# A change to a kernel

A Trainium2 kernel in raw Bass. Each change is traced through the code before it is run; then its result is given, and at the end why.

## The inputs

From the reference program:

~~~python
D_MODEL = 1024
BATCH = 1
SEQ = 256
DEPTH = 1
HEAD_DIM = 128
N_HEADS_MOBA = 8
N_HEADS_GDN = 8
MOBA_WIDTH = N_HEADS_MOBA * HEAD_DIM
GDN_WIDTH = N_HEADS_GDN * HEAD_DIM
MOBA_BLOCK = 256
MOBA_TOPK = 3
MOBA_Q_CHUNK = 32
GDN_CHUNK = 64
CONV_WIDTH = 4
ROPE_THETA = 10000.0
D_FF = -(-8 * D_MODEL // (3 * 256)) * 256
PLE_DIM = 256
EPS = 1e-6
IN_SIZES = (MOBA_WIDTH, MOBA_WIDTH, MOBA_WIDTH, 3 * GDN_WIDTH, GDN_WIDTH,
            N_HEADS_GDN, N_HEADS_GDN, D_MODEL, D_MODEL)
IN_SPLITS = tuple(int(s) for s in np.cumsum(IN_SIZES)[:-1])
IN_WIDTH = int(sum(IN_SIZES))
MEM_LEN = 256
DA_HEADS = 4
DA_QK_DIM = 64
DA_V_DIM = 2 * DA_QK_DIM
DA_WIDTH = DA_HEADS * DA_V_DIM
QK_WIDTH = DA_HEADS * 2 * DA_QK_DIM
POOL_WINDOWS = (2, 4, 8, 16)
POOL_GROUPS = len(POOL_WINDOWS)
POOL_WIDTH = D_MODEL - DA_WIDTH
POOL_GROUP_DIM = POOL_WIDTH // POOL_GROUPS
MIX_WIDTH = DA_WIDTH + POOL_WIDTH
IN_WIDTH_2 = 2 * QK_WIDTH + DA_WIDTH + POOL_WIDTH
ROPE_THETA_2 = 500000.0
def setup_inputs(seed=0):
    out = dict(first_inputs(seed))
    for name, value in second_inputs(seed + 1).items():
        if name != "x":
            out[name + "_2"] = value
    return out
def setup_inputs(seed=0):
    import zlib
    import numpy as np
    out = dict(_drawn_inputs(seed))
    spreads = {}
    factors = {'g_mix_pre_2': 4.329,
     'lambda_q1_2': 8.0,
     'lambda_k1_2': 4.389,
     'lambda_q2_2': 3.741,
     'lambda_k2_2': 2.784,
     'g_subln_2': 8.0,
     'g_mix_post_2': 5.521,
     'g_x_pre_2': 6.352,
     'g_mem_2': 4.304,
     'g_x_post_2': 19.439,
     'g_ffn_pre_2': 12.866,
     'g_ffn_post_2': 31.523}
    for name, (base, spread) in spreads.items():
        noise = np.random.default_rng([zlib.crc32(name.encode()), seed]).standard_normal(out[name].shape)
        drawn = base * np.exp(spread * noise) if base else spread * noise
        out[name] = __import__('jax').numpy.asarray(drawn.astype(out[name].dtype))
    for name, factor in factors.items():
        out[name] = (out[name] * factor).astype(out[name].dtype)
    return out
~~~

## The kernel

This version passes the check below. Parts that the changes do not touch are left out, as marked.

~~~python
from contextlib import ExitStack
import numpy as np
import concourse.bass as bass
from concourse import mybir
F32 = mybir.dt.float32
F32R = mybir.dt.float32r
I32 = mybir.dt.int32
ALU = mybir.AluOpType
ACT = mybir.ActivationFunctionType
AX = mybir.AxisListType
P = 128
SEQ = 256
NT = SEQ // P
D = 1024
KD = D // P
HD = 128
GH = 4
FF = 2816
KF = FF // P
# ... lines 20 to 28 left out
UNIT = 1024
# ... lines 30 to 39 left out
def constant_tables():
    i = np.arange(P)
    row, col = i[:, None], i[None, :]
# ... lines 43 to 68 left out
    def mark(self, *name):
        self.n += 1
        if name:
            self.names[name] = self.n
        return self.sem, 1
    def __call__(self, *name):
        return self.sem, (self.known[name] if self.known else 1)
def schedule():
# ... lines 77 to 90 left out
    s += [("xq",), ("cross",), ("xo",), ("norm", "x"), ("next", "x")]
    s += [("ffn", 2, c) for c in range(6)] + [("down", 2), ("norm", "ffn2")]
    return s
FILLING = {("decay", 0): [("moba", 0, 0)], ("tok", 0): [("moba", 0, 1)], ("feat", 0): [("moba", 0, 2)],
           ("att", 0): [("z", 0)], ("inv", 0): [("z", 1), ("ga", 0)],
           ("decay", 1): [("moba", 1, 0)], ("tok", 1): [("moba", 1, 1)], ("feat", 1): [("moba", 1, 2)],
# ... lines 97 to 103 stand in the diff
            ("cross",): [(("xkv", 3), 0, 4)]}
HEAD = 6
TAIL = 5
INPUT = {("proj_b",): ("yb",), ("w_out",): ("merge",), ("ffn", 1, 0): ("next", "mix"), ("ple_gate",): ("next", "ffn1"),
         ("in2", 0): ("next", "ple"), ("xq",): ("next", "mix2"), ("xo",): ("cross",), ("ffn", 2, 0): ("next", "x")}
SCHEDULE = schedule()
def weight_units(w):
    def columns(m, c0, n=512):
        per = UNIT // n
# ... lines 113 to 117 left out
    def of(step):
# ... lines 119 to 129 left out
        if kind == "ffn":
            n = 512 if step[2] < FF // 512 else FF % 512
            gate, up = ("w_ffn_gate", "w_ffn_up") if step[1] == 1 else ("w_gate_2", "w_up_2")
# ... lines 133 to 139 left out
    for step in SCHEDULE:
        if step in EMBEDDED:
# ... lines 142 to 147 left out
def build(nc, a, out, known):
# ... lines 149 to 151 left out
    UNITS = weight_units(w)
    FIRST, LAST = {}, {}
    NUMBER = {}
    for n, (step, j, _) in enumerate(UNITS):
        FIRST.setdefault(step, n)
        LAST[step] = n
        NUMBER[step, j] = n
# ... lines 159 to 162 left out
    SLOT, BEFORE = [], []
# ... lines 164 to 172 left out
    FREED = [next((n for n in range(len(UNITS)) if BEFORE[n] > u), len(UNITS)) for u in range(len(UNITS))]
    ENTRY = {n: o for o in (SCAN, GATE, OUT) for n in [next(n for n in range(OPENED[o], len(UNITS)) if SLOT[n] >= SPLIT)]}
    ctx = ExitStack()
    with ctx:
# ... lines 177 to 180 left out
        def place(name, shape, dt=F32, offset=None):
            size = 4 * int(np.prod(shape[1:]))
            if offset is None:
                offset = at[0]
                at[0] += -(-size // 32) * 32
            return nc.alloc_sbuf_tensor_at(name, list(shape), dt, offset=offset)
# ... lines 187 to 196 stand in the diff
        yL = place("yL", [P, KD, SEQ], F32R)
        B = at[0]
        hH = place("hH", [P, KF, SEQ], F32R, Y)
        hL = place("hL", [P, KF, SEQ], F32R, Y + KF * SEQ * 4)
        def big(name, kb, shape, dt=F32):
            return place(name, shape, dt, B + int(kb * KB))
# ... lines 203 to 233 left out
        sil = big("sil", 36, [P, NT, 512])
        hm = big("hm", 40, [P, NT, 512])
# ... lines 236 to 239 left out
        mem = big("mem", 60, [P, NT, D])
        xkT = big("xkT", 68, [P, KD, SEQ])
        lnm = big("lnm", 68, [P, KD])
        lnp = big("lnp", 72, [P, D])
        xv = big("xv", 76, [P, NT, D])
# ... lines 245 to 250 stand in the diff
        qk2 = big("qk2", 8, [P, NT, 2, 2 * GH, 64])
        v2 = big("v2", 16, [P, NT, GH, HD])
        u2 = big("u2", 20, [P, NT, 512])
# ... lines 254 to 275 left out
        ident, tri, ones = square(0), square(1), square(2)
# ... lines 277 to 282 left out
            at_ = base_t + 2 * NT * HD + ROPE2 + n * HALF
            return table[:, at_:at_ + HALF]
# ... lines 285 to 291 stand in the diff
        def each(ap, n):
            return ap.unsqueeze(1).to_broadcast([ap.shape[0], n, ap.shape[1]])
        ss = tiny(8)
        rv = tiny(16)
        rt = tiny(16)
        rstd0 = tiny(2)
        rstd_m = tiny(2)
        rstd_p = tiny(2)
        rstd_h = tiny(2)
# ... lines 301 to 315 left out
        rq2, kinv, kbr, vshare, less = tiny(8), tiny(8), tiny(8), tiny(8), tiny(4)
        warmth, rates0 = tiny(1), tiny(1)
        mx, nm, rs, ri = tiny(16), tiny(16), tiny(16), tiny(16)
        lam = tiny(4)
        posf = tiny(2)
        ang, kk, sn, cs = tiny(16), tiny(16), tiny(16), tiny(16)
# ... lines 322 to 327 stand in the diff
        pos_i = big("pos_i", 58, [P, NT], I32)
        psr = place("psr", [4, P], F32, Y + 12 * KB + 512)
        r2t = [place(f"r2t{n}", [P, 4 * GH * ROPE2], F32, Y + 10 * KB + 512 * n) for n in range(4)]
        L = [ctx.enter_context(nc.psum_tensor(f"L{n}", [P, 512], F32)) for n in range(4)]
        Q = [ctx.enter_context(nc.psum_tensor(f"Q{n}", [P, 512], F32)) for n in range(4)]
# ... lines 333 to 336 left out
        w_hi_there, w_lo_there, w_used = sem("w_hi_there"), sem("w_lo_there"), sem("w_used")
        PE = Done(tensor_done, known.get("pe"))
        AC = Done(scalar_done, known.get("act"))
        VE = Done(vector_done, known.get("dve"))
# ... lines 341 to 343 left out
        landed = {n: sem(f"{n}_landed") for n in load_names}
        stored = sem("stored")
        def fed(step, units=None):
            return w_used, (LAST[step] if units is None else NUMBER[step, units - 1]) + 1
# ... lines 348 to 350 left out
        def row(ap, n):
            return ap.rearrange("(o d) -> o d", o=1).to_broadcast([P, n])
# ... lines 353 to 358 stand in the diff
            pair = Q[2:4] if (gr, part) == (0, 1) else L[2 * (part % 2):2 * (part % 2) + 2]
            return pair[ct // 2][:, (ct % 2) * SEQ:(ct % 2 + 1) * SEQ]
        @block.sync
        def _(sp):
            for t in range(NT):
                sp.dma_start(x0[:, t, :], a["x"][0][t * P:(t + 1) * P, :]).then_inc(landed[f"x{t}"], 16)
            for n, (step, _, src) in enumerate(UNITS):
                if n >= RAW:
                    sp.wait_ge(w_lo_there, n - RAW + 1)
                dst = raw[:, n % RAW, :].rearrange("p (k n) -> p k n", k=src.shape[1])
                sp.dma_start(dst, src).then_inc(w_landed[n % RAW], 16)
                if n == RAW - 1:
                    sp.dma_start(ba_raw.rearrange("p (k n) -> p k n", k=KD),
                                 w["w_in"][:, COL["ba"]:COL["ba"] + 16].rearrange("(k p) n -> p k n", p=P)).then_inc(landed["ba"], 16)
                    sp.dma_start(dtb, row(a["dt_bias"][0], 8)).then_inc(landed["dtb"], 16)
                    sp.dma_start(alog, row(a["a_log"][0], 8)).then_inc(landed["alog"], 16)
                    sp.dma_start(gnorm, row(a["gdn_norm"][0], HD)).then_inc(landed["gnorm"], 16)
# ... lines 376 to 382 left out
        def _(pool):
            for n in range(len(UNITS)):
                pool.wait_ge(w_hi_there, n + 1)
                for half in range(2):
                    cc = slice(half * UNIT // 2, (half + 1) * UNIT // 2)
                    hi, lo = halves[SLOT[n]]
# ... lines 389 to 394 left out
        def _(pe):
            mm, turn = nc.tensor.matmul, nc.tensor.transpose
# ... lines 397 to 400 left out
            def unit(n, k):
                hi, lo = halves[SLOT[n]]
                return hi.rearrange("p (k n) -> p k n", k=k), lo.rearrange("p (k n) -> p k n", k=k)
            def column_unit(step, j, banks, n=512, sH=uH, sL=uL, tiles=range(NT), ks=None, used=1):
                n0 = NUMBER[step, j]
                per = UNIT // n
                ks = range(per) if ks is None else ks
                if 0 in tiles and 0 in ks:
                    pe.wait_ge(w_lo_there, n0 + 1)
                wH, wL = unit(n0, per)
                k_tiles, k0 = KD, (j % (KD // per)) * per
                if len(tiles) == 2:
                    for i in ks:
                        k = k0 + i
                        for t in tiles:
                            last = split_mm(banks[t][:, 0:n], sH[:, k, t * P:(t + 1) * P], sL[:, k, t * P:(t + 1) * P],
                                            wH[:, i, :], wL[:, i, :], k == 0, k == k_tiles - 1)
                else:
                    t = tiles[0]
                    for i in range(per):
                        k = k0 + i
                        last = split_mm(banks[t][:, 0:n], sH[:, k, t * P:(t + 1) * P], sL[:, k, t * P:(t + 1) * P],
                                        wH[:, i, :], wL[:, i, :], k == 0, k == k_tiles - 1)
                if 1 in tiles and per - 1 in ks:
                    if used:
                        last.then_inc(w_used, used)
                elif 1 not in tiles and k == k_tiles - 1:
                    last.then_inc(*PE.mark(step, "first tile"))
            def row_piece(step, j, t, c, sH, sL, k_tiles):
                n0 = NUMBER[step, j]
                if t == 0 and c == 0:
                    pe.wait_ge(w_lo_there, n0 + 1)
                wH, wL = unit(n0, 2)
# ... lines 434 to 510 left out
            def skewed_columns(first, second, first_banks, second_banks):
# ... lines 512 to 528 left out
                column_unit(first[0], first[1] + 1, first_banks, tiles=(1,))
                bank_free(source, 1, 1)
                for j in range(2):
                    column_unit(second[0], second[1] + j, second_banks, tiles=(1,), used=0)
                wait_low(source, 1, 1)
# ... lines 534 to 539 stand in the diff
                      ("moba", 0, 1): ([L[0], L[1]], [VE(("conv", 0, 2), "taps done")]),
                      ("moba", 1, 1): ([L[0], L[1]], [VE(("conv", 1, 2), "taps done")]),
                      ("moba", 0, 2): ([L[2], L[3]], [VE(("moba", 0, 0), "rope", 1)]),
# ... lines 543 to 550 left out
            def fill(step, i, ks=None):
                n = FIRST[FILLING[step][0]] + i
                f, j = next((f, n - FIRST[f]) for f in FILLING[step] if FIRST[f] <= n <= LAST[f])
                banks, free_ = inside[f]
# ... lines 555 to 592 left out
            def embed():
                pe.wait_ge(*VE(("p",), "lo"))
                for k in range(2):
                    n = NUMBER[("ple",), k]
                    pe.wait_ge(w_lo_there, n + 1)
                    wH, wL = unit(n, 2)
# ... lines 599 to 612 left out
            def keys(step, banks, between=None):
                for pair in range(2):
                    if pair and between:
                        between()
                    for k in range(KD):
                        n0 = NUMBER[step, k // 2]
                        if pair == 0 and k % 2 == 0:
                            pe.wait_ge(w_lo_there, n0 + 1)
                        wH, wL = unit(n0, 2)
# ... lines 622 to 679 left out
            def conv(gr, part, inside_=None):
                step = ("conv", gr, part)
                n0 = FIRST[step]
# ... lines 683 to 760 left out
            for step in SCHEDULE:
# ... lines 762 to 885 left out
                elif kind == "inv":
# ... lines 887 to 889 left out
                    def place(bank, d, t, pair):
                        c0 = (2 * t + pair) * HALF
                        return bank[d, c0:c0 + HALF]
# ... lines 893 to 982 left out
                        keys(step, [L[0], L[2]], last_probs)
                elif kind == "ffn":
# ... lines 985 to 1029 stand in the diff
                    else:
                        for c in range(2):
                            for j in range(KF - TAIL, KF):
                                row_piece(step, j, 1, c, hH, hL, KF)
                elif kind == "in2":
# ... lines 1035 to 1037 left out
                    elif c == 3:
# ... lines 1039 to 1042 left out
                        pe.wait_ge(landed["psc"], 16)
                        turn(Q[3][:, 0:4], psr[:, :], ident[0:4, 0:4]).then_inc(*PE.mark(("pool",), "scale"))
                        heads2(0)
                    elif c == 2:
                        pe.wait_ge(*AC(("in2", 1), 1))
                        pe.wait_ge(*VE(("in2", 1), "rope", 1))
                        for j in range(4):
                            if j == 2:
                                pe.wait_ge(*VE(("pool",), "scale"))
                                heads2(1)
                            column_unit(step, j, [L[1], L[3]])
                        pe.wait_ge(landed["poolm"], 16)
# ... lines 1055 to 1062 left out
                elif kind == "diff":
                    pe.wait_ge(*AC(("heads2",), "heads", 3))
                    banks = diff_banks
# ... lines 1066 to 1124 left out
        def _(act):
            made = [0]
            copy, actf = nc.scalar.copy, nc.scalar.activation
            def split_up_to(n):
                while made[0] < min(n, len(UNITS)):
                    u = made[0]
                    act.wait_ge(w_landed[u % RAW], 16 * (u // RAW + 1))
                    if BEFORE[u] >= 0:
                        act.wait_ge(w_used, BEFORE[u] + 1)
                    opened = ENTRY.get(u)
                    if opened == SCAN:
                        act.wait_ge(*PE(("scan", 1), "o", 1))
                        act.wait_ge(*VE(("scan", 1), "sum", 1))
                    elif opened == GATE:
                        act.wait_ge(*VE(("e",), "e", 3))
                    elif opened == OUT:
                        act.wait_ge(*VE(("dnorm",), "da", 2 * GH - 1))
                    copy(halves[SLOT[u]][0], raw[:, u % RAW, :]).then_inc(w_hi_there, 1)
                    made[0] += 1
# ... lines 1144 to 1152 left out
            def split_freed(step, j):
                split_up_to(FREED[NUMBER[step, j]])
# ... lines 1155 to 1164 left out
            def heads2(part):
                dst = dkT if part else dqT
                for pair in range(2):
                    b = 2 * part + pair
                    act.wait_ge(*PE(("heads2",), "turned", b))
                    actf(dst[:, 2 * pair:2 * pair + 2, :], Q[b][:].rearrange("p (h d) -> p h d", h=2), ACT.Copy,
                         scale=1.0 if part else 0.125).then_inc(*AC.mark(("heads2",), "heads", b))
            def cross_heads(t):
                act.wait_ge(*PE(("cross",), "turned", t, 1))
                actf(cqT[:, 4:8, t * P:(t + 1) * P], Q[1][:].rearrange("p (k n) -> p k n", k=4), ACT.Copy, scale=1.0 / 16).then_inc(*AC.mark(("cross",), "heads", t))
            def cross_exp(t):
                for i in range(GH):
                    n_ = t * GH + i
                    act.wait_ge(*VE(("cross",), "max", t, i // 2))
                    actf(cp[:, t, i, :], L[2 * t + i // 2][:, (i % 2) * SEQ:(i % 2 + 1) * SEQ], ACT.Exp,
                         bias=nm[:, n_:n_ + 1], accum_out=rs[:, n_:n_ + 1]).then_inc(*AC.mark(("cross",), "exp", t, i))
            def cross_probs(t):
                for j in range(2):
                    act.wait_ge(*PE(("cross",), "probs turned", t, j))
                    copy(cpT[:, j, :, t * P:(t + 1) * P], Q[2 * t + j][:].rearrange("p (h d) -> p h d", h=GH)).then_inc(*AC.mark(("cross",), "probs", t, j))
            def cross_hi(t):
                for c in range(2):
                    act.wait_ge(*PE(("cross",), "out", t, c))
                    copy(uH[:, 4 * c:4 * c + 4, t * P:(t + 1) * P], Q[2 * t + c][:].rearrange("p (h d) -> p h d", h=4)).then_inc(*AC.mark(("cross",), "hi", t, c))
            def kept(what, t, c):
                act.wait_ge(*VE(("norm", what), "next", t, c))
                copy(h[:, t, c * 512:(c + 1) * 512], L[2 * t + c][:]).then_inc(*AC.mark(("norm", what), "kept", t, c))
            def square_sum(what, t):
                act.wait_ge(*AC(("norm", what), "kept", t, 1))
                actf(tmp[:, t, :], h[:, t, :], ACT.Square, accum_out=ss[:, 4 + t:5 + t]).then_inc(*AC.mark(("next", what), "hss", t))
            def row_sum(what, b):
                t, c = b // 2, b % 2
                src_step = SOURCE[what]
                act.wait_ge(*(PE(src_step, "bank", b) if b < 3 else fed(src_step)))
                cc = slice(c * 512, (c + 1) * 512)
                if what == "ple":
# ... lines 1201 to 1206 stand in the diff
                actf(cv, cv, ACT.Silu).then_inc(*AC.mark(("conv", gr, part), "silu"))
            def load(name, dst, src, *waits, **how):
                for wt in waits:
                    act.wait_ge(*wt)
                act.dma_start(dst, src, **how).then_inc(landed[name], 16)
            def parameters(what):
                done = VE(("norm", what), "next", 1, 1)
                if what == "mix":
                    load("gA_ffn1", gA[:], row(a["ln_post_ffn"][0], D), done)
                    load("p", pt[:], tokens(a["p"][0, 0]))
                    load("lnp", lnp[:], row(a["ln_ple"][0], D))
                    load("pos", pos_i[:], a["positions_2"][0].rearrange("(t p) -> p t", p=P), allow_slow_non_contiguous=True)
                    for n, v_ in enumerate(("lambda_q1_2", "lambda_k1_2", "lambda_q2_2", "lambda_k2_2")):
                        act.dma_start(lamv[:, n, :], row(a[v_], 64)).then_inc(landed["lamv"], 16)
                if what == "ffn1":
                    load("gB_ple", gB[:], row(a["g_mix_pre_2"], D), done)
                    load("gA_mix2", gA[:], row(a["g_mix_post_2"], D))
                if what == "ple":
                    load("gB_mix2", gB[:], row(a["g_x_pre_2"], D), done)
                    load("psc", psr[:], a["pool_scale_2"].rearrange("(g c) -> g c", c=P))
                    load("wpool", wpool[:], a["w_pool_2"].rearrange("g c d -> c g d"))
                    load("gsub", gsub[:], row(a["g_subln_2"], HD))
                    load("poolm", poolm[:].rearrange("p a b c -> p (a b c)"), a["pool_table"])
                if what == "mix2":
                    load("gA_x", gA[:], row(a["g_x_post_2"], D), done)
                    load("gB_x", gB[:], row(a["g_ffn_pre_2"], D))
                if what == "x":
                    load("gA_ffn2", gA[:], row(a["g_ffn_post_2"], D), done)
# ... lines 1235 to 1239 left out
            consumed = 0
            for step in SCHEDULE:
                kind = step[0]
                if step in LAST:
                    consumed = max(consumed, LAST[step] + 1)
# ... lines 1245 to 1317 left out
                elif kind == "moba":
                    _, gr, part = step
# ... lines 1320 to 1329 left out
                elif kind == "att":
                    gr = step[1]
                    outs = [qTa[:, 0:2, :], qTa[:, 2:4, :], kTa[:, 0:2, :], kTa[:, 2:4, :]]
                    for b in range(4):
                        act.wait_ge(*PE(step, "turned", b))
                        actf(outs[b], Q[b][:].rearrange("p (h d) -> p h d", h=2), ACT.Copy,
                             scale=float(HD) ** -0.5 if b < 2 else 1.0).then_inc(*AC.mark(step, "heads", b))
# ... lines 1337 to 1354 left out
                elif kind in ("z", "ga", "gb"):
# ... lines 1356 to 1359 left out
                    banks = {"z": ((0, 1), (2, 3)), "ga": ((0, 1), (0, 1)), "gb": ((2, 3), (0, 1))}[kind][c]
# ... lines 1361 to 1363 left out
                elif kind == "inv":
# ... lines 1365 to 1375 left out
                    for odd, of in enumerate(diagonal):
                        turned = Q[2][of, :].rearrange("p (n b d) -> p n b d", n=NT * 2, b=2)
# ... lines 1378 to 1381 left out
                elif kind == "scan":
# ... lines 1383 to 1387 left out
                    for t in range(NT):
                        act.wait_ge(*PE(step, "o", t))
                        ot = Q[t][:].rearrange("p (h d) -> p h d", h=GH)
                        actf(sq[t][:], ot, ACT.Square).then_inc(*AC.mark(step, "sq", t))
# ... lines 1392 to 1405 left out
                elif kind == "merge":
# ... lines 1407 to 1409 left out
                    split_freed(("proj_b",), 7)
# ... lines 1411 to 1413 left out
                elif kind in ("w_out", "ple_gate"):
                    split_freed(step, KD - TAIL - 1)
# ... lines 1416 to 1422 stand in the diff
                        act.wait_ge(landed["lnm"], 16)
                        for j in range(4):
                            act.wait_ge(*PE(("mem",), "turned", j))
                            for i in range(2):
                                k = 2 * j + i
                                last = actf(mH[:, k, :], Q[j][:, i * SEQ:(i + 1) * SEQ], ACT.Copy, scale=lnm[:, k:k + 1])
                            last.then_inc(*AC.mark(("mem",), "hi", j))
                        split_past(step, 5)
                        act.wait_ge(*PE(("p",), "turned"))
                        copy(pH[:], Q[3][:].rearrange("p (k n) -> p k n", k=2)).then_inc(*AC.mark(("p",), "hi"))
                        split_past(step, 8)
                        act.wait_ge(*fed(("ple",)))
                        for b in range(4):
                            actf(xv[:, b // 2, b % 2 * 512:(b % 2 + 1) * 512], Q[b][:], ACT.Square, scale=D ** -0.5,
                                 accum_out=ss_p[:, b:b + 1]).then_inc(*AC.mark(("e",), "ss", b))
# ... lines 1438 to 1485 left out
                        square_sum(what, 1)
                elif kind == "ffn":
# ... lines 1488 to 1522 stand in the diff
                    def projected(t):
                        src = L[(0, 1, 1, 0)[c] + 2 * t][:]
# ... lines 1525 to 1530 left out
                        actf(dst, src, ACT.Copy, scale=rstd_h[:, t:t + 1]).then_inc(*AC.mark(step, t))
                    if c == 0:
                        split_past(step, 1)
                        for t in range(NT):
                            act.wait_ge(*VE(("next", "ple"), "rstd", t))
# ... lines 1536 to 1538 left out
                            if t == 0:
                                act.wait_ge(*PE(step, "first tile"))
                                projected(0)
                                split_past(step, 3)
                        act.wait_ge(*fed(step))
# ... lines 1544 to 1638 left out
        def _(dve):
            V = nc.vector
            def v(ins, *name):
                ins.then_inc(*VE.mark(*name))
                dve.wait_ge(vector_done, VE.n)
# ... lines 1644 to 1648 left out
            def tt(out_, x_, y_, op, *name):
                v(V.tensor_tensor(out_, x_, y_, op), *name)
# ... lines 1651 to 1655 left out
            def stt(out_, x_, s_, y_, op0, op1, *name):
                v(V.scalar_tensor_tensor(out=out_, in0=x_, scalar=s_, in1=y_, op0=op0, op1=op1), *name)
# ... lines 1658 to 1684 left out
            def heads(bank, n=GH):
                return bank[:].rearrange("p (h d) -> p h d", h=n)
# ... lines 1687 to 1700 left out
            def gained(what, b):
                c = b % 2
                dve.wait_ge(*AC(("norm", what), "ss", b))
                v(V.tensor_tensor(L[b][:], L[b][:], gA[:, c * 512:(c + 1) * 512], ALU.mult))
            def root(what, t):
                if RES[what][0]:
                    dve.wait_ge(*AC(("norm", what), "ss", 2 * t + 1))
                    ts(rv[:, t:t + 1], ss[:, 2 * t:2 * t + 1], ss[:, 2 * t + 1:2 * t + 2], EPS, ALU.add, ALU.add)
                    rsqrt_one(rstd_o[:, t:t + 1], rv[:, t:t + 1])
            def added(what, t, half):
# ... lines 1711 to 1718 left out
                else:
                    dve.wait_ge(*AC(step, "gate", t, half))
                    v(V.tensor_tensor(L[b][:], L[b][:], e[:, t, cc], ALU.mult))
                    v(V.tensor_tensor(to, L[b][:], h[:, t, cc], ALU.add), *name)
            def scaled(what, t, half):
# ... lines 1724 to 1729 stand in the diff
                    ts(rv[:, t:t + 1], ss[:, 4 + t:5 + t], 1.0 / D, EPS, ALU.mult, ALU.add)
                    rsqrt_one(rstd_h[:, t:t + 1], rv[:, t:t + 1], ("next", what), "rstd", t)
            def roped(step, t):
                _, gr, part = step
                if t == 0:
                    dve.wait_ge(*fed(step))
                    if gr == 1 and part == 0:
                        dve.wait_ge(*PE(("att", 0), "turned", 3))
# ... lines 1738 to 1760 left out
            for step in SCHEDULE:
# ... lines 1762 to 1775 left out
                        vector_next(V.tensor_scalar(xn0[:, 1, cc], x0[:, 1, cc], rstd0[:, 1:2], None, ALU.mult), step, "scaled", 1, j)
# ... lines 1777 to 1783 left out
                                vector_next(V.tensor_scalar(uH[:, k, :], Q[j][:, i * SEQ:(i + 1) * SEQ], gain0[:, k:k + 1], None, ALU.mult), step, "hi", k)
# ... lines 1785 to 1794 left out
                    v(V.tensor_copy(baT[0:16, :], Q[0][0:16, 0:SEQ]), step, "turned")
# ... lines 1796 to 1804 left out
                elif kind == "conv":
                    _, gr, part = step
# ... lines 1807 to 1857 left out
                elif kind == "moba":
                    _, gr, part = step
# ... lines 1860 to 1888 left out
                elif kind == "att":
# ... lines 1890 to 1912 left out
                    for b in range(2):
                        dve.wait_ge(*AC(step, "hi", b))
                        k0 = gr * GH + 2 * b
# ... lines 1916 to 2022 left out
                elif kind == "next":
# ... lines 2024 to 2040 left out
                    else:
                        added(what, 1, 1)
                        scaled(what, 1, 1)
                        lo_half(step, 1, 0)
                    lo_half(step, 1, 1)
                    row_root(what, 0)
                    row_root(what, 1)
# ... lines 2048 to 2074 stand in the diff
                            dve.wait_ge(*AC(("mem",), "hi", j))
                            for i in range(2):
                                k = 2 * j + i
                                stt(mL[:, k, :], Q[j][:, i * SEQ:(i + 1) * SEQ], lnm[:, k:k + 1], mH[:, k, :].bitcast(F32),
                                    ALU.mult, ALU.subtract, *((("mem",), "lo", j) if i else ()))
                        dve.wait_ge(*AC(("p",), "hi"))
                        tt(pL[:], heads(Q[3], 2), pH[:].bitcast(F32), ALU.subtract, ("p",), "lo")
                        dve.wait_ge(landed["lnp"], 16)
                        for t in range(NT):
                            dve.wait_ge(*AC(("e",), "ss", 2 * t + 1))
# ... lines 2085 to 2089 left out
                        dve.wait_ge(landed["pos"], 16)
# ... lines 2091 to 2109 left out
                elif kind == "in2":
# ... lines 2111 to 2114 left out
                    for t in range(NT):
# ... lines 2116 to 2118 left out
                        c_, s_ = each(cs3[:, t, :], 2 * GH), each(sn3[:, t, :], 2 * GH)
# ... lines 2120 to 2200 left out
def kernel(**inputs):
# ... lines 2202 to 2210 left out
    _, known = program({})
    nc, _ = program(known)
    r = run_bass_kernel_spmd(nc, [arrays], core_ids=[0])
    return r.results[0]["out"]
~~~

## The check

Each version is built for the chip and then run in the instruction-level simulator with its race detector on. The run must end, and the outputs must be finite and agree with the reference within bounds. A version can fail by a data race, a semaphore race, a deadlock, NaN or inf, wrong values, a read of memory that it has not written, or a refusal by the build. The simulator fills memory that was never written with NaN and refuses most reads of bytes that still belong to an earlier tile. The race detector takes semaphore waits and drains, with what follows from them, as order. Queue order serves between TensorE's matmuls and transposes, except in the row-tile case below; on another engine it does not order a compute instruction's write after an earlier compute instruction's read, whatever the distance. It also counts as data races, when nothing orders them, two engines on one PSUM bank and 32-partition quadrant, reads included; two matmuls from different row tiles of one tiling mode into one bank and quadrant; and two Pool instructions in which different Q7 cores both read or both write the same 16 partitions, the cores being counted from each operand's start partition. A wait on an engine's compute instruction covers its earlier compute instructions. Most reads of SBUF or PSUM bytes last written under another tensor's name are refused, padding included.

## Change 1, to the kernel above

~~~diff
--- before.py
+++ after.py
@@ -97,7 +97,9 @@
            ("att", 1): [("ga", 1)], ("inv", 1): [("gb", 0), ("gb", 1)],
            ("yb",): [("proj_a",)]}
 INSIDE = {f for fs in FILLING.values() for f in fs}
-ROW_ORDER = {("out2",): (4, 5, 6, 7, 0, 1, 2, 3)}
+ROW_ORDER = {("out2",): (4, 5, 6, 7, 0, 1, 2, 3),
+             ("down", 1): (*range(4, FF // P), 0, 1, 2, 3),
+             ("down", 2): (*range(4, FF // P), 0, 1, 2, 3)}
 EMBEDDED = {("down", 1): [(("down", 1), 0, 9), (("ple",), 0, 2), (("down", 1), 9, 22)],
             ("dnorm",): [(("xkv", 2), 0, 4), (("out2",), 0, 4)],
             ("out2",): [(("out2",), 4, 8)],
@@ -187,10 +189,10 @@
         raw = place("raw", [P, RAW, UNIT])
         w_hi = place("w_hi", [P, SPLIT, UNIT], F32R)
         w_lo = place("w_lo", [P, SPLIT, UNIT], F32R)
-        uH = place("uH", [P, KD, SEQ], F32R)
-        uL = place("uL", [P, KD, SEQ], F32R)
+        uu = place("uu", [P, 2, KD, SEQ], F32R)
+        uH, uL = uu[:, 0], uu[:, 1]
         table = place("table", [P, 5 * P + 2 * NT * HD + ROPE2 + LEVELS * HALF])
-        small = place("small", [P, 960])
+        small = place("small", [P, 960 + SEQ])
         at[0] += (base - at[0]) % SPAN
         Y = at[0]
         yH = place("yH", [P, KD, SEQ], F32R)
@@ -245,6 +247,7 @@
         mH = big("mH", 84, [P, KD, SEQ], F32R)
         mL = big("mL", 92, [P, KD, SEQ], F32R)
         pt = big("pt", 52, [P, NT, PLE])
+        small_part = big("small_part", 0, [P, 4, SEQ])
         pH = big("pH", 54, [P, PLE // P, SEQ], F32R)
         pL = big("pL", 56, [P, PLE // P, SEQ], F32R)
         poolm = big("poolm", 0, [P, 4, NT, SEQ])
@@ -285,7 +288,7 @@
         free = [0]
         def tiny(n):
             free[0] += n
-            assert free[0] <= 960
+            assert free[0] <= 960 + SEQ
             return small[:, free[0] - n:free[0]]
         def over(ap, n):
             return ap.unsqueeze(2).to_broadcast([P, ap.shape[1], n])
@@ -322,6 +325,7 @@
         snr, csr = kk, ang
         psc = tiny(4)
         r1, floor = tiny(8), tiny(8)
+        row_h = tiny(SEQ)
         baH = big("baH", 36, [P, KD, 16], F32R)
         baL = big("baL", 37, [P, KD, 16], F32R)
         baT = big("baT", 64, [P, SEQ])
@@ -353,6 +357,11 @@
         SOURCE = {"mix": ("w_out",), "ffn1": ("down", 1), "ple": ("ple_gate",), "mix2": ("out2",), "x": ("xo",), "ffn2": ("down", 2)}
         RES = {"mix": ("ln_post_mix", "ln_pre_ffn"), "ffn1": ("ln_post_ffn", None), "ple": (None, "g_mix_pre_2"),
                "mix2": ("g_mix_post_2", "g_x_pre_2"), "x": ("g_x_post_2", "g_ffn_pre_2"), "ffn2": ("g_ffn_post_2", None)}
+        gates = Q
+        def ups(c):
+            return L if c < 5 else Q[2:4]
+        def hidden_part(f):
+            return sil[:, f // 2, (f % 2) * SEQ:(f % 2 + 1) * SEQ]
         def conv_bank(gr, part, ct):
             if (gr, part) == (0, 0):
                 return L[ct][:, 0:SEQ]
@@ -534,6 +543,11 @@
                 column_unit(first[0], first[1] + 2, first_banks, tiles=(1,))
                 column_unit(first[0], first[1] + 3, first_banks, tiles=(1,), used=3)
                 for j in range(2, 4):
+                    if j == 3 and first[0][0] == "ffn":
+                        for t in range(NT):
+                            pe.wait_ge(*VE(source, "rstd", t))
+                            last = mm(Q[0][:, t * P:(t + 1) * P], rstd_h[:, t:t + 1].to_broadcast([P, P]), ident, start=True, stop=True)
+                        last.then_inc(*PE.mark(first[0], "row"))
                     column_unit(second[0], second[1] + j, second_banks)
             inside = {("moba", 0, 0): ([L[2], L[3]], [VE(("conv", 0, 1), "taps done")]),
                       ("moba", 1, 0): ([L[2], L[3]], [VE(("conv", 1, 1), "taps done")]),
@@ -985,45 +999,62 @@
                     _, blk, c = step
                     n = 512 if c < 5 else 256
                     half = (LAST[step] + 1 - FIRST[step]) // 2
-                    if c > 1:
-                        pe.wait_ge(*AC(("ffn", blk, c - 1), "silu", 1))
                     if c == 0:
                         skewed_columns((step, 0), (step, half), [L[0], L[2]], [L[1], L[3]])
                         continue
-                    for j in range(half):
-                        column_unit(step, j, [Q[0], Q[1]] if c == 1 else [L[0], L[2]], n)
-                    if c > 0:
-                        prev = ("ffn", blk, c - 1)
-                        pe.wait_ge(*VE(prev, "hidden", 1))
-                        for j in range(2):
-                            for i in range(2):
-                                for t in range(NT):
-                                    last = turn(Q[2 * (c % 2) + j][:, i * SEQ + t * P:i * SEQ + (t + 1) * P],
-                                                hm[:, t, (2 * j + i) * P:(2 * j + i + 1) * P], ident)
-                            last.then_inc(*PE.mark(prev, "turned", j))
-                    for j in range(half, 2 * half):
-                        column_unit(step, j, [L[1], L[3]] if c < 5 else [Q[1], Q[0]], n)
+                    prev = ("ffn", blk, c - 1)
+                    per = UNIT // n
+                    for j in range(2 * half):
+                        n0 = NUMBER[step, j]
+                        pe.wait_ge(w_lo_there, n0 + 1)
+                        wH, wL = unit(n0, per)
+                        banks = gates if j < half else ups(c)
+                        for i in range(per):
+                            k = (j % half) * per + i
+                            for f in range(n // P):
+                                if k == 0:
+                                    if j == 0 and c == 1:
+                                        pe.wait_ge(*VE(prev, "row"))
+                                    elif j == 0:
+                                        pe.wait_ge(*AC(prev, "silu", f))
+                                    elif c == 1:
+                                        pe.wait_ge(*VE(prev, "hidden", 1))
+                                    elif c == 5:
+                                        pe.wait_ge(*AC(prev, "silu", 2 + f))
+                                    else:
+                                        pe.wait_ge(*VE(prev, "lo", f))
+                                feature = slice(f * P, (f + 1) * P)
+                                if k < KD - 1:
+                                    mm(banks[f][:].rearrange("p (a n) -> p a n", a=2), wH[:, i, feature], uu[:, :, k, :], start=k == 0, stop=False)
+                                    last = mm(banks[f][:, 0:SEQ], wL[:, i, feature], uH[:, k, :], start=False, stop=False)
+                                else:
+                                    mm(banks[f][:, 0:SEQ], wL[:, i, feature], uH[:, k, :], start=False, stop=False)
+                                    last = mm(banks[f][:].rearrange("p (a n) -> p a n", a=2), wH[:, i, feature], uu[:, :, k, :], start=False, stop=True)
+                        last.then_inc(w_used, 1)
                 elif kind == "down":
                     blk = step[1]
-                    prev = ("ffn", blk, 5)
-                    pe.wait_ge(*AC(prev, "silu", 1))
-                    free_ = [VE(("ffn", blk, 4), "hidden", t) for t in range(NT) for _ in range(2)]
+                    prev = ("ffn", blk, 0)
+                    free_ = [VE(("ffn", blk, 4), "lo", b) for b in range(4)]
                     for k in range(KF - TAIL):
                         if k == 1:
-                            pe.wait_ge(*VE(prev, "hidden", 1))
-                            for i in range(2):
-                                for t in range(NT):
-                                    last = turn(Q[0][:, i * SEQ + t * P:i * SEQ + (t + 1) * P], hm[:, t, i * P:(i + 1) * P], ident)
-                            last.then_inc(*PE.mark(prev, "turned", 0))
-                        elif k == 3 and blk == 1:
-                            pe.wait_ge(*VE(prev, "lo", 0))
+                            pe.wait_ge(*AC(("ffn", blk, 5), "silu", 1))
+                            for j in range(2):
+                                for i in range(2):
+                                    for t in range(NT):
+                                        last = turn(Q[j][:, i * SEQ + t * P:i * SEQ + (t + 1) * P],
+                                                    hm[:, t, (2 * j + i) * P:(2 * j + i + 1) * P], ident)
+                                last.then_inc(*PE.mark(prev, "turned", j))
+                        elif k == 4 and blk == 1:
+                            pe.wait_ge(*VE(prev, "lo", 1))
+                            pe.wait_ge(*VE(("ffn", blk, 5), "lo", 1))
                             turn_tiles(("mem",), mem, range(4), lambda j, t: AC(("mem",), "scaled", t))
                         elif k == 6 and blk == 1:
                             turn_embedding()
                         elif k == 9 and blk == 1:
                             embed()
                         row_unit(step, k, hH, hL, KF, free_ if k == 0 else None)
-                    pe.wait_ge(*VE(prev, "lo", 0))
+                    pe.wait_ge(*VE(prev, "lo", 1))
+                    pe.wait_ge(*VE(("ffn", blk, 5), "lo", 1))
                     row_tail(step, hH, hL, KF, KF - TAIL, 0)
                     if blk == 1:
                         row_tail(step, hH, hL, KF, KF - TAIL, 1, following(step))
@@ -1201,6 +1232,13 @@
                     actf(L[b][:], L[b][:], ACT.Sigmoid).then_inc(*AC.mark(("norm", what), "gate", t, c))
                 else:
                     actf(hg[:, t, cc], L[b][:], ACT.Square, scale=D ** -0.5, accum_out=ss[:, b:b + 1]).then_inc(*AC.mark(("norm", what), "ss", b))
+            def up_parts(step, count):
+                act.wait_ge(*fed(step))
+                for f in range(count):
+                    copy(small_part[:, f, :], ups(step[2])[f][:, SEQ:]).then_inc(*AC.mark(step, "up part", f))
+            def hidden_high(step, f):
+                act.wait_ge(*VE(step, "hidden", f))
+                copy(hH[:, 4 * step[2] + f, :], ups(step[2])[f][:, 0:SEQ]).then_inc(*AC.mark(step, "hi", f))
             def silu(gr, part):
                 act.wait_ge(*VE(("conv", gr, part), "taps done"))
                 cv = C[:, part * GH:(part + 1) * GH, :]
@@ -1416,7 +1454,15 @@
                     if kind == "ple_gate":
                         parameters("ffn1")
                 elif kind == "down":
-                    prev = ("ffn", step[1], 5)
+                    blk = step[1]
+                    up_parts(("ffn", blk, 5), 2)
+                    for f in range(2):
+                        hidden_high(("ffn", blk, 5), f)
+                    split_up_to(FREED[FIRST[step] - 1])
+                    for j in range(2):
+                        prev = ("ffn", blk, 0)
+                        act.wait_ge(*PE(prev, "turned", j))
+                        copy(hH[:, 2 * j:2 * j + 2, :], Q[j][:].rearrange("p (k n) -> p k n", k=2)).then_inc(*AC.mark(prev, "hi", j))
                     if step[1] == 1:
                         split_past(step, 2)
                         act.wait_ge(w_used, CLOSED[SCAN] + 1)
@@ -1488,35 +1534,39 @@
                     _, blk, c = step
                     n = 512 if c < 5 else 256
                     half = (LAST[step] + 1 - FIRST[step]) // 2
+                    if c == 0:
+                        split_up_to(FREED[FIRST[step] + half - 1] - 1)
+                        act.wait_ge(*fed(step, half))
+                        act.wait_ge(*VE(("next", "mix" if blk == 1 else "x"), "rstd", 1))
+                        for t in range(NT):
+                            actf(sil[:, t, :], L[2 * t][:], ACT.Silu, scale=rstd_h[:, t:t + 1]).then_inc(*AC.mark(step, "silu", t))
+                        split_freed(step, 2 * half - 2)
+                        parameters("mix" if blk == 1 else "x")
+                        split_up_to(FREED[consumed - 1] - 1)
+                        continue
+                    if c > 1:
+                        up_parts(("ffn", blk, c - 1), 4)
+                    for f in range(4 if c > 1 else 0):
+                        hidden_high(("ffn", blk, c - 1), f)
+                        if f < half:
+                            split_up_to(FREED[FIRST[step] + f] - (f == half - 1))
                     split_up_to(FREED[FIRST[step] + half - 1] - 1)
                     act.wait_ge(*fed(step, half))
-                    if c > 0:
-                        act.wait_ge(*VE(("ffn", blk, c - 1), "hidden", 1))
-                    else:
-                        act.wait_ge(*VE(("next", "mix" if blk == 1 else "x"), "rstd", 1))
-                    for t in range(NT):
-                        gate = Q[t] if c == 1 else L[2 * t]
-                        actf(sil[:, t, 0:n], gate[:, 0:n], ACT.Silu, scale=rstd_h[:, t:t + 1]).then_inc(*AC.mark(step, "silu", t))
-                    if c == 0:
-                        split_freed(step, 2 * half - 2)
-                        parameters("mix" if blk == 1 else "x")
-                    todo = ([c - 1] if c > 0 else []) + ([5] if c == 5 else [])
-                    for c_ in todo:
-                        prev = ("ffn", blk, c_)
-                        if c_ == 5:
-                            split_up_to(FREED[FIRST[("down", blk)] - 1])
-                        elif (blk, c) == (1, 1):
-                            act.wait_ge(landed["mem"], 16)
-                            for t in range(NT):
-                                actf(xv[:, t, :], mem[:, t, :], ACT.Square, accum_out=ss[:, 4 + t:5 + t]).then_inc(*AC.mark(("mem",), "ss", t))
-                        elif (blk, c) == (1, 3):
-                            for t in range(NT):
-                                act.wait_ge(*VE(("mem",), "rstd", t))
-                                actf(mem[:, t, :], mem[:, t, :], ACT.Copy, scale=rstd_m[:, t:t + 1]).then_inc(*AC.mark(("mem",), "scaled", t))
-                        for j in range(2 if c_ < 5 else 1):
-                            act.wait_ge(*PE(prev, "turned", j))
-                            bank = Q[2 * ((c_ + 1) % 2) + j]
-                            copy(hH[:, 4 * c_ + 2 * j:4 * c_ + 2 * j + 2, :], bank[:].rearrange("p (k n) -> p k n", k=2)).then_inc(*AC.mark(prev, "hi", j))
+                    for f in range(n // P):
+                        copy(small_part[:, f, :], gates[f][:, SEQ:]).then_inc(*AC.mark(step, "gate part", f))
+                    for f in range(n // P):
+                        act.wait_ge(*VE(step, "gate", f))
+                        actf(hidden_part(f), gates[f][:, 0:SEQ], ACT.Silu).then_inc(*AC.mark(step, "silu", f))
+                        if f == 1:
+                            split_up_to(FREED[FIRST[step] + half])
+                    if (blk, c) == (1, 1):
+                        act.wait_ge(landed["mem"], 16)
+                        for t in range(NT):
+                            actf(xv[:, t, :], mem[:, t, :], ACT.Square, accum_out=ss[:, 4 + t:5 + t]).then_inc(*AC.mark(("mem",), "ss", t))
+                    elif (blk, c) == (1, 3):
+                        for t in range(NT):
+                            act.wait_ge(*VE(("mem",), "rstd", t))
+                            actf(mem[:, t, :], mem[:, t, :], ACT.Copy, scale=rstd_m[:, t:t + 1]).then_inc(*AC.mark(("mem",), "scaled", t))
                     split_up_to(FREED[consumed - 1] - 1)
                 elif kind == "in2":
                     c = step[1]
@@ -1724,6 +1774,23 @@
                 if RES[what][1]:
                     b, cc = 2 * t + half, slice(half * 512, (half + 1) * 512)
                     v(V.tensor_tensor(hg[:, t, cc], L[b][:], gB[:, cc], ALU.mult), ("norm", what), "next", t, half)
+            def summed(bank, f, *name):
+                tt(bank[:, 0:SEQ], bank[:, 0:SEQ], small_part[:, f, :], ALU.add)
+                tt(bank[:, 0:SEQ], bank[:, 0:SEQ], row_h, ALU.mult, *name)
+            def hidden_out(step, count):
+                banks = ups(step[2])
+                def low(f):
+                    dve.wait_ge(*AC(step, "hi", f))
+                    k = 4 * step[2] + f
+                    tt(hL[:, k, :], banks[f][:, 0:SEQ], hH[:, k, :].bitcast(F32), ALU.subtract, step, "lo", f)
+                for f in range(count):
+                    dve.wait_ge(*AC(step, "up part", f))
+                    summed(banks[f], f)
+                    dve.wait_ge(*AC(step, "silu", f))
+                    tt(banks[f][:, 0:SEQ], banks[f][:, 0:SEQ], hidden_part(f), ALU.mult, step, "hidden", f)
+                    if f:
+                        low(f - 1)
+                low(count - 1)
             def row_root(what, t):
                 if RES[what][1]:
                     dve.wait_ge(*AC(("next", what), "hss", t))
@@ -2048,27 +2115,30 @@
                 elif kind == "ffn":
                     _, blk, c = step
                     n = 512 if c < 5 else 256
-                    def low(c_, j):
-                        prev = ("ffn", blk, c_)
-                        dve.wait_ge(*AC(prev, "hi", j))
-                        k0 = 4 * c_ + 2 * j
-                        tt(hL[:, k0:k0 + 2, :], heads(Q[2 * ((c_ + 1) % 2) + j], 2), hH[:, k0:k0 + 2, :].bitcast(F32), ALU.subtract, prev, "lo", j)
-                    if c > 0:
-                        low(c - 1, 0)
-                        low(c - 1, 1)
+                    if c > 1:
+                        hidden_out(("ffn", blk, c - 1), 4)
                     if (blk, c) == (1, 2):
                         for t in range(NT):
                             dve.wait_ge(*AC(("mem",), "ss", t))
                             ts(rv[:, t:t + 1], ss[:, 4 + t:5 + t], 1.0 / D, EPS, ALU.mult, ALU.add)
                             rsqrt_one(rstd_m[:, t:t + 1], rv[:, t:t + 1], ("mem",), "rstd", t)
-                    dve.wait_ge(*fed(step))
-                    for t in range(NT):
-                        dve.wait_ge(*AC(step, "silu", t))
-                        up = L[2 * t + 1][:, 0:n] if c < 5 else Q[1 - t][:, 0:n]
-                        stt(hm[:, t, 0:n], up, rstd_h[:, t:t + 1], sil[:, t, 0:n], ALU.mult, ALU.mult, step, "hidden", t)
-                    if c == 5:
-                        low(5, 0)
+                    if c == 0:
+                        dve.wait_ge(*PE(step, "row"))
+                        v(V.tensor_copy(row_h, Q[0][:, 0:SEQ]), step, "row")
+                        dve.wait_ge(*fed(step))
+                        for t in range(NT):
+                            dve.wait_ge(*AC(step, "silu", t))
+                            stt(hm[:, t, :], L[2 * t + 1][:], rstd_h[:, t:t + 1], sil[:, t, :], ALU.mult, ALU.mult, step, "hidden", t)
+                        continue
+                    for f in range(n // P):
+                        dve.wait_ge(*AC(step, "gate part", f))
+                        summed(gates[f], f, step, "gate", f)
                 elif kind == "down":
+                    hidden_out(("ffn", step[1], 5), 2)
+                    for j in range(2):
+                        prev = ("ffn", step[1], 0)
+                        dve.wait_ge(*AC(prev, "hi", j))
+                        tt(hL[:, 2 * j:2 * j + 2, :], heads(Q[j], 2), hH[:, 2 * j:2 * j + 2, :].bitcast(F32), ALU.subtract, prev, "lo", j)
                     if step[1] == 1:
                         dve.wait_ge(landed["lnm"], 16)
                         for j in range(4):
~~~

### Trace

1. Hunks in order.
- `ROW_ORDER` gains ("down",1) and ("down",2): tiles 4..21, then 0..3.
- `uH`, `uL` become views of one tensor `uu` [P,2,8,256]; `small` grows by 256 floats.
- `small_part` is new, [P,4,256], 4 KiB at B+0.
- `tiny` limit rises; `row_h` is 256 floats of `small`.
- `gates = Q`; `ups(c)` is L for c<5, Q[2:4] for c=5; `hidden_part` cuts `sil` in four.
- `skewed_columns` gains two matmuls into Q[0], marked "row".
- PE ffn for c>0 keeps weights stationary, so features lie on partitions; only c=0 is transposed, now in "down", whose waits change.
- ACT gains `up_parts` and `hidden_high`; its down and ffn branches are rewritten.
- DVE gains `summed` and `hidden_out`; its ffn and down branches are rewritten.

2. Space and views. `uu` holds the same 16 KiB as the two former tensors. `small` grows 1 KiB before the padding `at[0] += (base - at[0]) % SPAN`; `base`, `SPAN` and the total are left out, so no sum can be formed. The old tiny total was at most 960, so `row_h` fits under 1216.

3. The row matmul. `mm(Q[0][:, t*P:...], rstd_h[:, t:t+1].to_broadcast([P, P]), ident, ...)` has stationary element rstd[p] for every column, so out[m,n] = sum over p of rstd[p]·ident[p,n] = rstd[n]. That is the per-token scale repeated on all partitions, as the feature-major layout needs. The second `start=True` clears bits, not data, and its columns 128..255 differ from the first's. The Trainium skill's PSUM page says `first_mm` leaves data intact. Is Q[0] free? PE waits `VE(source, "rstd", t)`, and `row_root` runs on DVE after `lo_half(step, 1, 1)`. Q[0]'s earlier readers are therefore done. DVE copies it to `row_h` after `PE(step, "row")`.

4. Gate arithmetic. For c=1: n=512, per=2, half=4; j=0 gives k=0,1, j=3 gives k=6,7. The first matmul writes a 512-column bank: wH·uH in 0:256 and wH·uL in 256:512; then wL·uH adds to 0:256. Only k=0 has `start=True`, once per bank. At k=7 the pair comes last with stop. For c=5: n=256, per=4, half=2, f=0,1; two units give k=0..7. `summed` adds the second half and multiplies by `row_h`, giving the former three products. Each DVE operation has one PSUM input: `small_part`, `row_h`, `hidden_part` and `hH` are SBUF.

5. Bank reuse. Gates of c=1 wait `VE(prev, "row")`; later ones wait `AC(prev, "silu", f)`, the last reader of Q[f]. Ups of c=1 wait hidden 1 of c=0, which follows the silu reads of L[0] and L[2]. Ups of c=2..4 wait `VE(prev, "lo", f)`, the last read of L[f] and itself after ACT's "hi". Ups of c=5 use Q[2+f] and wait silu 2+f of c=4. ACT copies bank f while DVE works on another bank, or waits for it. No collision appears here.

6. `small_part` and `sil` reuse. Up parts of c-1 overwrite gate parts of c-1 only after ACT waited for every `VE(step, "gate", f)` in its silu loop. Gate parts of c come after `hidden_high` waited for all four "hidden" marks, which follow `summed`. `sil` is rewritten by silu of c after gate of c, which DVE issues after `hidden_out` of c-1. `hm` is written only at c=0 and stays until "down"; the former version kept it live over the same steps.

7. Could ACT's splits form a cycle? In `hidden_high` for c=2, `split_up_to(FREED[FIRST[step] + f] - ...)` waits at most for gate units of c. PE's gate units need silu of c-1, already issued. At f==1 of the silu loop, ACT waits for the first up unit; that unit needs "lo" of c-1, whose "hi" copies are already issued. DVE needs nothing newer from ACT for those. At c=5 it needs silu of c=4, done. No cycle is shown.

8. Down, transposition. PE at position 1 waits `AC(("ffn", blk, 5), "silu", 1)`, which frees Q[0] and Q[1]; it turns `hm` of c=0 there. `hm` was written at hidden 1 of c=0, long waited for. ACT copies to `hH[:, 0:4]` and DVE writes the low part. For blk 1, position 4 waits lo 1 of both c=0 and c=5 before Q is used for `mem`.

9. Down, which tile each position reads. `KF` = 22, `TAIL` = 5, so `for k in range(KF - TAIL)` runs positions 0..16. With the new order, position p<18 is tile 4+p: position 0 is tile 4, 12 is tile 16, 16 is tile 20, 17 is tile 21, and 18..21 are tiles 0..3. The lines that apply `ROW_ORDER` are left out; this reading fits the tail waits, which expect tiles 0..3 to be late. Tile 20 is 4·5+0, the first tile of c=5.

10. Is tile 20 ordered before position 16? Its low half is written by `tt(hL[:, k, :], ..., step, "lo", f)` with step c=5, f=0. For blk 1 the branch `k == 4 and blk == 1` waits `VE(("ffn", blk, 5), "lo", 1)`, so position 16 is covered. For blk 2 that branch is not taken. The printed wait on c=5's lo stands after the loop, before `row_tail`. The waits at positions 0 and 1 are c=4's "lo" and c=5's silu, both before c=5's low half.

11. Could another chain cover it? Position 16 also waits `w_lo_there`, which leads back through Pool to ACT's weight copy. If that copy comes after `hidden_high` on ACT, it covers `hH` tile 20. It does not cover `hL`: ACT waits only `VE(step, "hidden", f)`, and DVE's order in `hidden_out` is hidden 0, hidden 1, then `low(0)`, `low(1)`. The mark hidden 1 precedes `low(0)`. ACT's next waits are PE "turned" and weight counts, and the printed ENTRY waits concern earlier steps. PE receives nothing from DVE later than c=5's hidden 1 between positions 1 and 16 of blk 2.

12. Was this covered before? Formerly tiles 20 and 21 sat at positions 20 and 21, inside the tail and behind the wait. The reordering moved tile 20 to the last loop position, one place ahead of the same wait. Time probably lets DVE finish, so values may be right, but no semaphore orders the write before PE's read.

13. Weighing. The arithmetic, bank reuse and scratch reuse close; the layout total cannot be formed. The fault met is in the second FFN's down projection: PE reads `hL[:, 20, :]` at position 16 with nothing ordering DVE's `low(0)` of ("ffn", 2, 5) before it. It holds on every schedule for a detector that takes waits as order. The forecast is a data race on SBUF; the remaining doubt is the left-out body of `row_unit` and its use of `ROW_ORDER`.

Verdict before the run: it fails with a data race (chance of passing: 17 in 100).

### Result

The version read memory that it had not written, or went out of bounds.

~~~text
RuntimeError: Attempt to read data for sbuf tensor hH_57 (id: 14) accessed memory that's potentially conflicting with
  - small_part_104 (line 188, 
~~~

## Trying a fix

The message, cut after `line 188`, refuses a read of `hH_57` (id 14) over bytes of `small_part_104`; 188 belongs to `small_part`. `yH` and `yL` take 8 KiB each, so `B` is `Y` plus 16 KiB. `hH` has 22 tiles of 1 KiB from `Y`; `big("small_part", 0, ...)` therefore lies on tiles 16..19. After c=4's highs are written there, c=5's gate and up parts overwrite tiles 16 and 17, which "down" still reads. The scratch needs 4 KiB unused until then: tiles 0..3 at `Y` are written only in "down", after both "hidden" marks of c=5. Step 10's fault is separate: blk 2 reads `hL` tile 20 at position 16 before waiting for its low half. A wait goes there too.

~~~diff
--- before.py
+++ after.py
@@ -248,5 +248,5 @@
         mL = big("mL", 92, [P, KD, SEQ], F32R)
         pt = big("pt", 52, [P, NT, PLE])
-        small_part = big("small_part", 0, [P, 4, SEQ])
+        small_part = place("small_part", [P, 4, SEQ], F32, Y)
         pH = big("pH", 54, [P, PLE // P, SEQ], F32R)
         pL = big("pL", 56, [P, PLE // P, SEQ], F32R)
@@ -1053,4 +1053,6 @@
                         elif k == 9 and blk == 1:
                             embed()
+                        if k == KF - TAIL - 1:
+                            pe.wait_ge(*VE(("ffn", blk, 5), "lo", 1))
                         row_unit(step, k, hH, hL, KF, free_ if k == 0 else None)
                     pe.wait_ge(*VE(prev, "lo", 1))
~~~

The scratch at `Y` covers only tiles 0..3, whose ACT copies follow DVE's last scratch reads through "hidden" 0 and 1. Total space is unchanged. The added wait orders tile 20 before position 16 and needs only ACT and DVE work that precedes the c=0 copies, so no cycle appears. The remaining risk is a fault that the first one hid, such as values or left-out uses of `ROW_ORDER`; a pass is likelier than not. Chance of passing: 77 in 100.

The patched version passed the check.

The run confirms the two edits together; neither was run alone, and the patched version was not run on a chip. The patch cures the overlap by placing the scratch at `Y` and keeps the whole change. Its wait before position 16 also covers the low half of tile 21, where "lo" 0 would do for tile 20, so it is a little wider than needed. The later wait on c=5's "lo" is now redundant. One detail of the try needs correcting: by the diff's line numbers, line 188 is the `return` of `place`, which every placed tensor shares, so the tensor's name and not the line points to `small_part`.

## Why change 1 failed

The rule that decides the case is the check's: most reads of SBUF or PSUM bytes last written under another tensor's name are refused. Before the change no scratch that the printed FFN code writes lay inside `hH`, so its tiles kept their bytes until "down" read them. Likely the refused read is PE's of tile 16 in the first "down". By the code, a chip would be harmed: the product would use partial sums as hidden values.

The second fault rests on the rule that PE's read of DVE's output needs a wait that covers the write; the engines of a chip are ordered only by semaphores too. That position 16 reads tile 20, and that `row_unit` holds no covering wait, is inferred, since the lines that apply `ROW_ORDER` and the body of `row_unit` are left out. Formerly the wait before the tail did so.

The trace in hindsight. Step 6 went wrong, headed "`small_part` and `sil` reuse". It tested `small_part` only against its own later writes and assumed that bytes at `big` offset 0 had no other owner. Step 2 stopped at the space total, which was not needed, since the printed placements decide the overlap. Step 13's claim that "scratch reuse close" is therefore false, and so is its ranking: the overwrite happens in the first FFN, before the second.

The race of steps 10 to 12 is a separate matter. That the race alone would fail was not run.

To carry over. When a change places a new scratch tensor at a fixed offset, turn the offset into the base of every other placed tensor and compare byte ranges, then lifetimes, with each one live at the same time, including those placed from a different base such as `Y`.
